# Two-layer mixer, memory attention, dense FFN and routed mixture of experts

A Trainium2 kernel in Tile, and a series of changes to it. Each change is traced through the code, then its result is given.

The kernel runs two layers over 256 tokens: a mixer, attention to a memory, a dense FFN in layer 0 and an eight-expert MoE in layer 1. A Stream loads weight chunks from the SP queue, and ACT and DVE split most parts into a high and a low F32R tile that PE multiplies in several passes. Raw chunks, split tiles, gathered tokens xg and large hidden tiles hl share the slots of tag "r"; a tile gets its slot at its first write, in code order within the tag. In moe, sort() ranks experts by token count and writes which, and weight chunks of places 1 to 7 take their address from which through dynamic. Tile derives the waits that the data needs from the order of reads and writes in the code.

## The inputs

The reference program's inputs, by name, type and shape:

~~~text
x: float32 [1, 256, 1024]
mem: float32 [1, 256, 1024]
norm_mix_g: float32 [2, 1024]
w_in: float32 [2, 1024, 2368]
conv_a_w: float32 [2, 31, 384]
conv_a_b: float32 [2, 384]
ln_a_g: float32 [2, 384]
ln_a_b: float32 [2, 384]
conv_b_w: float32 [2, 3, 320]
ln_c_g: float32 [2, 320]
ln_c_b: float32 [2, 320]
gmlp_ws: float32 [2, 5, 128, 128]
gmlp_b: float32 [2, 5, 128]
mix_out_g: float32 [2, 1024]
w_mix_out: float32 [2, 1024, 1024]
norm_x_g: float32 [2, 1024]
norm_mem_g: float32 [2, 1024]
w_xq: float32 [2, 1024, 1024]
w_xkv: float32 [2, 1024, 2048]
w_xo: float32 [2, 1024, 1024]
norm_ffn_g: float32 [2, 1024]
ffn_w_gate: float32 [1, 1024, 2816]
ffn_w_up: float32 [1, 1024, 2816]
ffn_w_down: float32 [1, 2816, 1024]
moe_router: float32 [1, 1024, 8]
moe_w_gate: float32 [1, 8, 1024, 3584]
moe_w_up: float32 [1, 8, 1024, 3584]
moe_w_down: float32 [1, 8, 3584, 1024]
norm_final_g: float32 [1024]
~~~

## The kernel

This version passes the check below. Parts that the changes do not touch are left out, as marked.

~~~python
import contextlib
import numpy as np
import concourse.bass as bass
from concourse import mybir
F32 = mybir.dt.float32
F32R = mybir.dt.float32r
BF16 = mybir.dt.bfloat16
I32 = mybir.dt.int32
AF = mybir.ActivationFunctionType
OP = mybir.AluOpType
AX = mybir.AxisListType
SP_ = mybir.EngineType.SP
P = 128
D = 1024
S = 256
NT = S // P
KC = D // P
AW, BW, CW = 384, 320, 320
AK, BK = 31, 3
HEADS = 4
FF = 2816
NE = 8
FE = 3584
EPS = 1e-6
RSQRT_SEED = 1597463007.0
C_MIX, C_X, C_MEM, C_FFN, C_OUT = 0, 8, 16, 24, 32
C_AW, C_AB, C_BW, C_GB = 40, 133, 136, 145
NCC = 150
KORD = [6, 7, 4, 5, 3, 0, 1, 2]
ORDER = ["L 13 s b k a 4 k 5 k m 8 g 11 r k k 41 k 68 k 30 x t k 183 v1000 v8 33",
         "7 b s a k k k 4 m g 23 k k r k 42 k 86 v 31 t 14 v4 66"]
TAPS = [(3, 4, 1), (3, 4, 2)]
SCALE_A = [1, 1]
ATTEND = ["q0 q1 S0 q2 S1 T0 q3 O0 T1 S2 S3 O1.T2.T3.O2.O3.",
          "q0 q1 S0 q2 T0 S1 q3 T1 O0 S2 S3 O1..T2 T3.O2 O3.."]
FULL = ["1111111110001100", "0110001111101100"]
SPL = [(j * 512, min(512, FF - j * 512)) for j in range((FF + 511) // 512)]
KEPT = 3
R_BUFS = 22
M_BUFS = 8
SPLIT_BUFS, SPLIT_AHEAD = 3, 3
WIDE_BUFS, WIDE_AHEAD = 5, 8
WIDE_LOAD = 7
HALF = 64
SMALL = 4
LEAD = 3
NJ = FE // 512
SMALL_BUFS = 24
def trunk(tc, x, xt_in, mem, mt_in, wa, wb, wc, wl0, wk1, wl1, wff, wmoe, cc, tk, moec, ident_d, gfin, out):
    nc = tc.nc
    PE, ACT, DVE, POOL = nc.tensor, nc.scalar, nc.vector, nc.gpsimd
    with contextlib.ExitStack() as c:
        c.enter_context(tc.manual_schedule())
        cp = c.enter_context(tc.tile_pool(name="cp", bufs=1))
        rp = c.enter_context(tc.tile_pool(name="rp", bufs=R_BUFS))
        mp = c.enter_context(tc.tile_pool(name="mp", bufs=M_BUFS))
        sp = c.enter_context(tc.tile_pool(name="sp", bufs=SMALL_BUFS))
        pp = c.enter_context(tc.tile_pool(name="pp", bufs=8, space=bass.MemoryType.PSUM))
        n_ = [0]
        def nm(s):
            n_[0] += 1
            return f"{s}{n_[0]}"
        def R(shape, dt=F32, s="r"):
            return rp.tile(shape, dt, name=nm(s), tag="r")
        def M(shape, dt=F32, s="m"):
            return mp.tile(shape, dt, name=nm(s), tag="m")
        def T(shape, dt=F32):
            return sp.tile(shape, dt, name=nm("t"), tag="t")
        def mm(s="mm"):
            return pp.tile([P, 512], F32, name=nm(s), tag="mm")
        h = [cp.tile([P, D], F32, name=f"h{t}") for t in range(NT)]
        ident = cp.tile([P, P], F32, name="ident")
        cct = cp.tile([P, 2 * NCC], F32, name="cct")
        warm = sp.tile([P, 1], F32, name="warm", tag="t")
        nc.gpsimd.memset(warm, 0.0)
        def table(f):
            ACT.activation(warm, warm, f)
        table(AF.Sigmoid)
        xraw = R([P, KC, S], s="xr")
        def load_first():
            nc.sync.dma_start(out=cct, in_=cc)
            for k0, k1 in ((0, 2), (2, 4), (4, 8)):
                nc.sync.dma_start(out=xraw[:, k0:k1], in_=xt_in[:, k0:k1])
        def load_rest():
            nc.sync.dma_start(out=h[0], in_=x[0:P, :])
            nc.sync.dma_start(out=h[1], in_=x[P:S, :])
            nc.sync.dma_start(out=ident, in_=ident_d)
        def col(l, i, n=1):
            return cct[:, l * NCC + i:l * NCC + i + n]
        bg = []
        def pop(n):
            while n and bg:
                q = bg.pop(0)
                q.pop(0)()
                if q:
                    bg.append(q)
                n -= 1
        class Stream:
            def __init__(self, srcs, ahead):
                self.src = srcs
                self.parts = [(i, j, w, f) for i, (_, w, full) in enumerate(srcs) for j, f in enumerate(full)]
                self.ahead = ahead
                self.raw, self.split, self.nd, self.ns, self.i = {}, {}, 0, 0, 0
                self.tiles = {}
                self.wide = False
            def dma(self, upto, then=None):
                while self.nd < min(upto, len(self.src)):
                    a, w, full = self.src[self.nd]
                    n = len(full)
                    r = R([P, n * w], s="w")
                    if callable(a):
# ... lines 112 to 114 left out
                    else:
                        for j in range(n):
                            nc.sync.dma_start(out=r[:, j * w:(j + 1) * w], in_=a[:, j * w:(j + 1) * w])
                            if then and j == 0:
                                then()
                    self.raw[self.nd] = r
                    self.nd += 1
            def do_split(self):
                c, j, w, full = self.parts[self.ns]
                self.dma(c + 1)
                if full:
                    self.split[self.ns] = self.raw[c][:, j * w:(j + 1) * w]
                    self.ns += 1
                    self.dma(c + self.ahead)
                    return
                n = len(self.src[c][2])
                if c not in self.tiles:
                    self.tiles = {c: (R([P, n * w], F32R, s="hi"),
                                      R([P, n * w], F32R, s="lo"))}
                hi, lo = self.tiles[c]
                m = n - j if self.wide else 1
                ws = slice(j * w, (j + m) * w)
                r = self.raw[c][:, ws]
                ACT.activation(hi[:, ws], r, AF.Copy)
                DVE.tensor_tensor(lo[:, ws], r, hi[:, ws].bitcast(F32), op=OP.subtract)
                for i in range(j, j + m):
                    ws = slice(i * w, (i + 1) * w)
                    self.split[self.ns] = hi[:, ws], lo[:, ws]
                    self.ns += 1
                self.dma(c + self.ahead)
            def get(self, held=0):
                i = self.i
                c0 = self.parts[i - held][0]
                ahead, bufs = (WIDE_AHEAD, WIDE_BUFS) if self.wide else (SPLIT_AHEAD, SPLIT_BUFS)
                while self.ns < min(i + 1 + ahead, len(self.parts)) and self.parts[self.ns][0] < c0 + bufs:
                    self.do_split()
                self.i += 1
                return self.split.pop(i)
            def many(self, n):
                return [self.get(held=j) for j in range(n)]
        def mm3(ps, ah, al, bh, bl, start, stop):
            PE.matmul(ps, ah, bh, start=start, stop=False)
            PE.matmul(ps, ah, bl, start=False, stop=False)
            PE.matmul(ps, al, bh, start=False, stop=stop)
        def tok(t):
            return slice(t * P, (t + 1) * P)
        def rsqrt(v, n):
# ... lines 162 to 177 left out
        class Rms:
            def __init__(self, src):
                self.src = src
                self.nt = len(src)
                self.ss = T([P, self.nt, 2])
            def sq(self, t, n):
                src = self.src[t][:, n * 512:(n + 1) * 512]
                ACT.activation(M([P, 512], BF16, s="jk"), src, AF.Square, accum_out=self.ss[:, t, n:n + 1])
            def r(self):
                v = T([P, self.nt])
                DVE.tensor_tensor(v, self.ss[:, :, 0], self.ss[:, :, 1], op=OP.add)
                DVE.tensor_scalar(v, v, 1.0 / D, EPS, op0=OP.mult, op1=OP.add)
                return rsqrt(v, self.nt)
            def all(self):
                for t in range(self.nt):
                    for n in range(2):
                        self.sq(t, n)
                return self.r()
        def evict_hl(hi, lo, ps):
            ACT.activation(hi, ps, AF.Copy)
            DVE.tensor_tensor(lo, ps, hi.bitcast(F32), op=OP.subtract)
        def evict_bank(items):
            for hi, lo, ps, g in items:
                ACT.activation(hi, ps, AF.Copy, scale=g)
            for hi, lo, ps, g in items:
                DVE.scalar_tensor_tensor(lo, ps, g, hi.bitcast(F32), op0=OP.mult, op1=OP.subtract)
        class XT:
            def __init__(self, s="xt"):
                self.t = [R([P, 2, 4, S], F32R, s=s) for _ in range(2)]
            def hi(self, k, sl=slice(None)):
                return self.t[k // 4][:, 0, k % 4, sl]
            def lo(self, k, sl=slice(None)):
                return self.t[k // 4][:, 1, k % 4, sl]
        def transpose_in(xt, xs, l, gcol, ks):
            for k0 in range(0, len(ks), 2):
                kk = ks[k0:k0 + 2]
                ps = mm().rearrange("p (k s) -> p k s", k=2)
                for j, k in enumerate(kk):
                    for t in range(NT):
                        PE.transpose(ps[:, j, tok(t)], xs[:, t, k * P:(k + 1) * P], ident)
                evict_bank([(xt.hi(k), xt.lo(k), ps[:, j, :], col(l, gcol + k)) for j, k in enumerate(kk)])
        class Norm:
            def __init__(self, l, gcol, split=True, more=()):
                self.l, self.g, self.split = l, gcol, split
                self.xt = XT() if split else None
                self.xf = None if split else R([P, KC, S], s="xf")
                self.rms = Rms(h + list(more))
            def T(self, t, k0s=(0, 4)):
                for k0 in k0s:
# ... lines 227 to 231 left out
                    if self.split:
                        evict_bank([(self.xt.hi(k, tok(t)), self.xt.lo(k, tok(t)), p_, g) for k, p_, g in src])
                    else:
                        for k, p_, g in src:
                            if k0:
                                ev = lambda k=k, p_=p_, g=g: DVE.tensor_scalar(
                                    self.xf[:, k, tok(t)], p_, g, None, op0=OP.mult)
                                if t:
# ... lines 240 to 244 left out
            def load(self, raw, k0, k1):
                ks = range(k0, k1)
                gs = [col(self.l, self.g + k) for k in ks]
                for k, g in zip(ks, gs):
                    ACT.activation(self.xt.hi(k), raw[:, k, :], AF.Copy, scale=g)
                for k, g in zip(ks, gs):
                    DVE.scalar_tensor_tensor(self.xt.lo(k), raw[:, k, :], g, self.xt.hi(k).bitcast(F32),
                                             op0=OP.mult, op1=OP.subtract)
            def stats(self):
                self.rms.sq(1, 1)
                self.r = self.rms.r()
        def proj_cm(st, xt, ps):
            wh, wl = st.get()
            for k in range(KC):
                w = slice(k * P, (k + 1) * P)
                mm3(ps, wh[:, w], wl[:, w], xt.hi(k), xt.lo(k), k == 0, k == KC - 1)
        def residual(accs, t, n):
            w = slice(n * 512, (n + 1) * 512)
            DVE.tensor_tensor(h[t][:, w], accs[t][n], h[t][:, w], op=OP.add)
        def out_parts(parts, ks, accs, src, first, last, nxt):
            for t in range(NT):
                for n in range(2):
                    w = slice(n * 512, (n + 1) * 512)
                    for i, k in enumerate(ks):
                        a, b = src(k, t)
                        mm3(accs[t][n], a, b, parts[i][0][:, w], parts[i][1][:, w],
                            first and i == 0, last and i == len(ks) - 1)
                    if last:
                        residual(accs, t, n)
                        if t == 1 and n == 0:
                            nxt.T(0)
                        if (t, n) != (1, 1):
                            nxt.rms.sq(t, n)
        def banks():
            return [[mm("acc") for _ in range(2)] for _ in range(NT)]
        def project_out(st, order, src, nxt, hook):
            accs = banks()
            for i, k in enumerate(order[:-3]):
                hook(i)
                out_parts([st.get()], [k], accs, src, i == 0, False, None)
            hook(KC - 3)
            out_parts(st.many(3), order[-3:], accs, src, False, True, nxt)
        mct = cp.tile([P, 256], F32, name="mct")
        rb = mct[:, 0:S]
        class MemRms:
            def load(self):
                self.m = R([P, NT, D], s="mem")
                nc.sync.dma_start(out=self.m, in_=mem.rearrange("(t p) d -> p t d", p=P))
            def rows(self):
                return [self.m[:, t, :] for t in range(NT)]
# ... lines 295 to 300 left out
            def spread(self):
                ps = mm()
                for t in range(NT):
                    PE.matmul(ps[:, tok(t)], self.one, self.d[:, t, :], start=True, stop=True)
                ACT.activation(rb, ps[:, 0:S], AF.Copy)
        mr = MemRms()
        class KV:
# ... lines 308 to 314 left out
            def keep_load(self, c):
                self.raw = R([P, 2, 1024], s="w")
                nc.sync.dma_start(out=self.raw, in_=wl1[c].rearrange("p (j w) -> p j w", j=2))
# ... lines 318 to 323 left out
            def load(self):
                self.mt = R([P, KC, S], s="mt")
                nc.sync.dma_start(out=self.mt, in_=mt_in)
# ... lines 327 to 352 left out
            def split_m(self, halves=(0, 1)):
                if halves[0] == 0:
                    self.ms = XT("ms")
                for i in halves:
# ... lines 357 to 359 left out
                    DVE.tensor_tensor(t[:, 1], src, t[:, 0].bitcast(F32), op=OP.subtract)
            def v_head(self, st, mid=None):
                hd = self.nv
                self.nv += 1
# ... lines 364 to 380 left out
            def kh(self, hd, d, i):
                return self.k[hd // 2][:, i, hd % 2, d, :]
            def vh(self, hd, m, d, i):
                return self.v[hd // 2][:, i, hd % 2, m, d * P:(d + 1) * P]
# ... lines 385 to 399 left out
        def mixer(l, st, kv, norm, start):
# ... lines 401 to 405 left out
            def load_tk():
                nc.sync.dma_start(out=tkt, in_=tk[l])
                nc.gpsimd.memset(wst[64:128, :, 0:64], 0.0)
# ... lines 409 to 417 left out
            def rr(t):
                return norm.r[:, t:t + 1]
# ... lines 420 to 475 left out
            def ln(dst, src, g, b, on_dve):
# ... lines 477 to 493 left out
                def affine(t):
                    DVE.tensor_tensor(dst[t], dst[t], g, op=OP.mult)
                    DVE.tensor_tensor(dst[t], dst[t], b, op=OP.add)
                return stats, affine
            def group_rms(c0, n, on_act):
                ng = n // 64
                ss = T([P, NT * ng])
# ... lines 501 to 547 left out
            def c_gate():
                for t in range(NT):
                    u = y[:, t, AW + BW:]
                    DVE.tensor_tensor(u, cm[t], u, op=OP.mult)
                sq_bc(5, 10)
            yt = XT()
            st_c, af_c = ln(cv, cv, lncg, lncb, 0)
            def affine_c():
                for t in range(NT):
                    af_c(t)
# ... lines 558 to 657 left out
            def osrc(k, t):
                hd, d = k // 2, k % 2
                return tuple(o[hd // 2][:, i, hd % 2, d, tok(t)] for i in range(2))
            acts = {"q": qproj, "S": scores, "T": p_transpose, "O": values}
            parts = ATTEND[l].split(".")
            def hook(i):
                for w in parts[i].split():
                    if w == "S0" and l == 0:
                        mr.spread()
                    acts[w[0]](int(w[1]))
            project_out(st, list(range(KC)), osrc, nxt, hook)
        later = []
        def pe_later(n=1):
            for _ in range(n):
                if later:
                    later.pop(0)()
        class Step:
            ahead = before = mid = nxt = half = done = None
        def up(st, s, accs, mid=None):
            np_ = s.w // 128
            per = 1024 // s.w
            def part(i, wh, wl, t):
                for j in range(per):
                    k = i * per + j
                    w = slice(j * s.w, (j + 1) * s.w)
                    a, b = s.x(k, t)
                    mm3(accs[t][:, 0:s.w], a, b, wh[:, w], wl[:, w], k == 0, k == KC - 1)
            if mid:
                parts = st.many(np_)
                for t in range(NT):
                    for i in range(np_):
                        part(i, *parts[i], t)
                        if t == 0 and i == np_ // 2 - 1:
                            mid()
            else:
                for i in range(np_):
                    w = st.get()
                    for t in range(NT):
                        part(i, *w, t)
        def act_T(s):
            s.ah, s.al = [], []
            both = R([P, NT, 2, 512], F32R, s="ah")
            for t in range(NT):
# ... lines 701 to 706 left out
                s.al.append(al)
        def down(st, s, hook=None):
            nf = s.w // P
            if s.first:
                s.box["acc"] = banks()
            accs = s.box["acc"]
            def src(f, t):
                fs = slice(f * P, (f + 1) * P)
                return s.ah[t][:, fs], s.al[t][:, fs]
            if s.nxt:
                out_parts(st.many(nf), list(range(nf)), accs, src, False, True, s.nxt)
                return
            for f in range(nf):
                wh, wl = st.get()
                for t in range(NT):
                    for n in range(2):
                        w = slice(n * 512, (n + 1) * 512)
                        mm3(accs[t][n], *src(f, t), wh[:, w], wl[:, w], s.first and f == 0, False)
                if f == nf // 2 - 1 and hook:
                    hook()
# ... lines 727 to 752 left out
            def first_mid():
                norm.T(1)
                table(AF.Silu)
                norm.stats()
# ... lines 757 to 770 left out
        twice = cp.tile([P, HALF], F32, name="twice")
        tri = cp.tile([P, 2, P], BF16, name="tri")
# ... lines 773 to 779 left out
        def route(norm):
# ... lines 781 to 784 left out
            def logits(t, ks):
                for k in ks:
                    PE.matmul(lp[:, t, :], norm.xf[:, k, tok(t)], rt[:, k, :], start=k == 0, stop=k == KC - 1)
# ... lines 788 to 817 left out
            slot = cp.tile([P, NT, NE], F32, name="slot")
            DVE.scalar_tensor_tensor(slot, pos, 1.0, sel, op0=OP.add, op1=OP.mult)
            comb = cp.tile([P, NT, NE], F32, name="comb")
            nmax = cp.tile([P, 1], I32, name="nmax")
            a, dm, ex, w1, w2 = T([P, NT, NE]), T([P, NT, 1]), T([P, NT]), T([P, NT]), T([P, NT])
            slotp = cp.tile([P, NT, NE], F32, name="slotp")
            combp = cp.tile([P, NT, NE], F32, name="combp")
            which = cp.tile([P, NE], I32, name="which")
            bases = cp.tile([P, NE], F32, name="bases")
            no = NE - 1
            sel7 = cp.tile([P, no, no], F32, name="sel7")
            def permute(dst, src):
# ... lines 830 to 833 left out
                DVE.tensor_reduce(dst[:, :, 1:], m, axis=AX.X, op=OP.add)
            def sort():
                n = T([P, NE])
                DVE.tensor_copy(n, cnt)
                mine = n[:, 1:].unsqueeze(2).to_broadcast([P, no, no])
                other = n[:, 1:].unsqueeze(1).to_broadcast([P, no, no])
                a, b = M([P, no, no], s="so"), M([P, no, no], s="so")
                DVE.tensor_tensor(a, mine, other, op=OP.is_gt)
                DVE.tensor_tensor(b, mine, other, op=OP.is_equal)
                DVE.tensor_tensor(b, b, earlier[:, 1:, 1:], op=OP.mult)
                DVE.tensor_tensor(a, a, b, op=OP.add)
                rk = T([P, no])
                DVE.tensor_reduce(rk, a, axis=AX.X, op=OP.add)
                DVE.tensor_scalar(rk, rk, 1.0, None, op0=OP.add)
                ids = iota[:, 0:no]
                DVE.tensor_tensor(sel7, rk.unsqueeze(1).to_broadcast([P, no, no]),
                                  ids.unsqueeze(2).to_broadcast([P, no, no]), op=OP.is_equal)
                DVE.tensor_tensor(a, sel7, ids.unsqueeze(1).to_broadcast([P, no, no]), op=OP.mult)
                wf = T([P, no])
                DVE.tensor_reduce(wf, a, axis=AX.X, op=OP.add)
                DVE.tensor_copy(which[:, 1:], wf)
                permute(slotp, slot)
                DVE.tensor_scalar(bases[:, 1:], rk, SMALL + 0.5, float(P - HALF), op0=OP.is_gt, op1=OP.mult)
                DVE.tensor_scalar(bases[:, 1:], bases[:, 1:], float(HALF), None, op0=OP.add)
                nc.gpsimd.memset(bases[:, 0:1], float(P))
                DVE.tensor_tensor(a[:, 0, :], sel7[:, SMALL - 1, :], n[:, 1:], op=OP.mult)
                mx = T([P, 2])
                DVE.tensor_reduce(mx[:, 0:1], a[:, 0, :], axis=AX.X, op=OP.add)
                DVE.tensor_scalar(mx[:, 0:1], mx[:, 0:1], float(P - HALF), None, op0=OP.add)
                DVE.tensor_reduce(mx[:, 1:2], n, axis=AX.X, op=OP.max)
                DVE.tensor_tensor(mx[:, 0:1], mx[:, 0:1], mx[:, 1:2], op=OP.max)
                DVE.tensor_copy(nmax, mx[:, 0:1])
            def weights():
                POOL.tensor_scalar(one, rank, 0.5, None, op0=OP.is_lt)
                POOL.tensor_tensor(two, sel, one, op=OP.subtract)
                POOL.tensor_tensor(a, two, one, op=OP.subtract)
                POOL.tensor_tensor(a, a, lg, op=OP.mult)
                for w in (4, 2):
                    POOL.tensor_tensor(a[:, :, 0:w], a[:, :, 0:w], a[:, :, w:2 * w], op=OP.add)
                POOL.tensor_tensor(dm, a[:, :, 0:1], a[:, :, 1:2], op=OP.add)
                for t in range(NT):
                    ACT.activation(ex[:, t:t + 1], dm[:, t, :], AF.Exp, scale=r[:, t:t + 1])
                table(AF.Silu)
            def combine():
# ... lines 878 to 884 left out
                permute(combp, comb)
            return (slot, comb, slotp, combp, which, bases, nmax, r, []), weights, sort, combine
        class Final:
            def load(self):
                self.x, self.g = R([P, NT, D], s="fin"), R([P, D], s="gf")
                nc.sync.dma_start(out=self.g, in_=gfin)
                self.rms = Rms(h)
            def r(self):
# ... lines 893 to 901 left out
                return y
            def all(self, part):
                for t, n in ((0, 0), (1, 0), (0, 1), (1, 1)):
                    part(t, n)
                    self.rms.sq(t, n)
                r = self.r()
                for t in range(NT):
                    for n in range(2):
                        w = slice(n * 512, (n + 1) * 512)
                        x = self.x[:, t, w]
                        DVE.scalar_tensor_tensor(x, h[t][:, w], r[:, t:t + 1], self.g[:, w], op0=OP.mult, op1=OP.mult)
                        nc.sync.dma_start(out=out[t * P:(t + 1) * P, w], in_=x)
        class Place:
            def __init__(self, run, i, small):
                self.run, self.i, self.small = run, i, small
                self.n = HALF if small else P
            def gather(self):
                i, n = self.i, self.n
                slot, r, src = self.run.slot, self.run.r, self.run.src
                def one_hot():
                    self.pg = M([P, NT, n], s="pg")
                    self.back_ = M([P, NT, P], s="pb")
                    for t in range(NT):
                        DVE.tensor_scalar(self.pg[:, t, :], iota[:, 0:n], slot[:, t, i:i + 1], r[:, t:t + 1],
                                          op0=OP.is_equal, op1=OP.mult)
                    for t in range(NT):
                        q = P // n
                        DVE.tensor_scalar(self.back_[:, t, :].rearrange("p (q n) -> p q n", q=q),
                                          iota[:, 0:n].unsqueeze(1).to_broadcast([P, q, n]),
                                          slot[:, t, i:i + 1], None, op0=OP.is_equal)
                    self.xg = R([P, KC, 2, n], F32R, s="xg")
                def block(k0):
                    m = 512 // n
                    ps = mm()
                    for j in range(m):
                        kk = slice((k0 + j) * P, (k0 + j + 1) * P)
                        for t in range(NT):
                            PE.matmul(ps[:, j * n:(j + 1) * n], src(t)[:, kk], self.pg[:, t, :],
                                      start=t == 0, stop=t == NT - 1)
                    evict_bank([(self.xg[:, k0 + j, 0], self.xg[:, k0 + j, 1], ps[:, j * n:(j + 1) * n],
                                 col(1, C_FFN + k0 + j)) for j in range(m)])
                def back():
                    ps = mm()
                    for t in range(NT):
                        PE.transpose(ps[:, tok(t)], self.back_[:, t, :], ident)
                    self.scat = M([P, S], F32R, s="sc")
                    ACT.activation(self.scat, ps[:, 0:S], AF.Copy)
                return [one_hot] + [lambda k=k: block(k) for k in range(0, KC, 512 // n)] + [back]
            def prepare(self):
                first, *rest = self.gather()
                first()
                later.extend(rest)
            def half(self, n, acc):
# ... lines 955 to 957 left out
                evict_hl(self.y[:, 0, w], self.y[:, 1, w], acc)
            def part(self, t, n):
                ps = mm()
                w = slice(n * 512, (n + 1) * 512)
                sc = self.scat[:, tok(t)]
                PE.matmul(ps, sc, self.y[:, 0, w], start=True, stop=False)
                PE.matmul(ps, sc, self.y[:, 1, w], start=False, stop=True)
                DVE.scalar_tensor_tensor(h[t][:, w], ps, self.run.comb[:, t, self.i:self.i + 1], h[t][:, w],
                                         op0=OP.mult, op1=OP.add)
            def done(self):
                later.append(lambda: None)
                for n in range(2):
                    for t in range(NT):
                        later.append(lambda t=t, n=n: self.part(t, n))
        class Block:
            def __init__(self, st, place, j):
                self.st, self.place, self.first, self.last = st, place, j == 0, j == NJ - 1
                self.small = place.small
            def product(self, x, out, items, first, last):
                if self.small:
                    ops = [(x[:, f].rearrange("p i s -> p (i s)"), it[i]) for i in range(2) for f, *it in items]
                else:
                    ops = [(x[:, f, i], w) for f, wh, wl in items for i, w in ((0, wh), (0, wl), (1, wh))]
                for i, (a, w) in enumerate(ops):
                    PE.matmul(out, a, w, start=first and i == 0, stop=last and i == len(ops) - 1)
            def up(self, out, mid=None):
                for c in range(2):
                    if c and mid:
                        mid()
                    items = []
                    for i, (wh, wl) in enumerate(self.st.many(2)):
                        items += [(4 * c + 2 * i + q, wh[:, q * 512:(q + 1) * 512], wl[:, q * 512:(q + 1) * 512])
                                  for q in range(2)]
                    self.product(self.place.xg, out, items, c == 0, c == 1)
            def copy(self, ps):
                m = M([P, 512], s="gu")
                ACT.activation(m, ps, AF.Copy)
                return m
            def turn(self, m):
                n = self.place.n
                ps = mm()
                for f in range(4):
                    w = m[:, f * P:(f + 1) * P]
                    if self.small:
                        PE.matmul(ps[:, f * n:(f + 1) * n], w, twice, start=True, stop=True)
                    else:
                        PE.transpose(ps[:, f * n:(f + 1) * n], w, ident)
                return ps[:, 0:4 * n]
            def gate(self):
                g = mm()
                self.up(g)
                if self.small:
                    self.g = self.copy(g)
                else:
                    self.a = M([P, 512], s="a")
                    ACT.activation(self.a, g, AF.Silu)
            def value(self, mid=None):
                u = mm()
                self.up(u, mid)
                if self.small:
                    self.u = self.copy(u)
                else:
                    DVE.tensor_tensor(self.a, u, self.a, op=OP.mult)
            def gated(self):
                if self.small:
                    ps = self.turn(self.g)
                    self.a = M([P, 4 * HALF], s="a")
                    ACT.activation(self.a, ps, AF.Silu)
            def hidden(self):
                if self.small:
                    DVE.tensor_tensor(self.a, self.turn(self.u), self.a, op=OP.mult)
                else:
                    self.a = self.turn(self.a)
            def parts(self):
                n = self.place.n
                self.hl = (M if self.small else R)([P, 4, 2, n], F32R, s="hl")
                v = self.a.rearrange("p (f s) -> p f s", f=4)
                hi, lo = self.hl[:, :, 0], self.hl[:, :, 1]
                ACT.activation(hi, v, AF.Copy)
                DVE.tensor_tensor(lo, v, hi.bitcast(F32), op=OP.subtract)
            def down(self, hook=None, end=None):
                p = self.place
                if self.first:
                    p.acc = [mm("acc") for _ in range(2)]
                for c in range(2):
                    parts = self.st.many(2)
                    for n in range(2):
                        w = slice(n * 512, (n + 1) * 512)
                        items = [(2 * c + i, wh[:, w], wl[:, w]) for i, (wh, wl) in enumerate(parts)]
                        self.product(self.hl, p.acc[n], items, self.first and c == 0, self.last and c == 1)
                        if self.last and c == 1:
                            p.half(n, p.acc[n])
                    if c == 0 and hook:
                        hook()
                if self.last:
                    (end or p.done)()
        class Run:
            def __init__(self, slot, comb, r, saved):
                self.slot, self.comb, self.r, self.saved = slot, comb, r, saved
            def src(self, t):
                return self.saved[0][:, t, :] if self.saved else h[t]
            def save(self):
                self.saved.append(R([P, NT, D], s="hs"))
                for t in range(NT):
                    ACT.activation(self.saved[0][:, t, :], h[t], AF.Copy)
            def blocks(self, st, steps, before):
                fin = Final()
                prev = None
                todo = [Block(st, p, j) for p, j in steps]
                for i, b in enumerate(todo):
                    last = i == len(todo) - 1
                    if i in before:
                        before[i]()
                    if last:
                        fin.load()
                    b.gate()
                    pe_later()
                    if prev:
                        prev.hidden()
                    pe_later()
                    b.value(prev and prev.parts)
                    pe_later()
                    b.gated()
                    def hidden():
                        b.hidden()
                        b.parts()
                    if prev:
                        prev.down(hidden if last else None)
                    pe_later()
                    prev = b
                while later:
                    pe_later()
                table(AF.Sqrt)
                prev.down(end=lambda: fin.all(prev.place.part))
        def merged():
            large = [(p, j) for p in [0] + list(range(1 + SMALL, NE)) for j in range(NJ)]
            small = [(p, j) for p in range(1, 1 + SMALL) for j in range(NJ)]
            order = large[:LEAD]
            for i in range(max(len(large) - LEAD, len(small))):
                order += small[i:i + 1] + large[LEAD + i:LEAD + i + 1]
            return order
        def chunks(order, at):
            src = []
            for i, (p, j) in enumerate(order):
                src += [at(p, 6 * j + c) for c in range(4)]
                if i:
                    q, k = order[i - 1]
                    src += [at(q, 6 * k + c) for c in (4, 5)]
            q, k = order[-1]
            src += [at(q, 6 * k + c) for c in (4, 5)]
            return [(a, 1024, (False, False)) for a in src]
        where = {}
        def dynamic(p, i):
            if not p:
                return wmoe[0, i]
            def ap():
                if p not in where:
                    where[p] = nc.values_load(where["tile"][0:1, p:p + 1], engines=[SP_], min_val=1, max_val=NE - 1)
                return wmoe[bass.ds(where[p], 1), i].rearrange("o p w -> (o p) w")
            return ap
        def moe(st, routed, weights, sort, combine):
            slot, comb, slotp, combp, which, bases, nmax, r, saved = routed
            where["tile"] = which
            order = merged()
            run = Run(slotp, combp, r, saved)
            places = [Place(run, p, 1 <= p <= SMALL) for p in range(NE)]
            places[0].run = Run(slot, comb, r, saved)
            st.wide = True
            first = places[0].gather()
            later.append(first.pop())
            later.append(combine)
            for i, f in enumerate(first):
                f()
                if i == 0:
                    for _ in range(2):
                        st.do_split()
                    weights()
                    sort()
            st.ahead = WIDE_LOAD
            before = {}
            at = {x: i for i, x in enumerate(order)}
            def add(i, f):
                before.setdefault(i, []).append(f)
            add(LEAD, run.save)
            for p in range(1, NE):
                add(max(1, at[p, 0] - 3), places[p].prepare)
            run.blocks(st, [(places[p], j) for p, j in order],
                       {i: lambda fs=fs: [f() for f in fs] for i, fs in before.items()})
        def moe_rest(routed):
            slot, comb, slotp, combp, which, bases, nmax, r, saved = routed
            here = T([P, NT, NE])
            DVE.tensor_tensor(here, slot, bases.unsqueeze(1).to_broadcast([P, NT, NE]), op=OP.subtract)
            run = Run(here, comb, r, saved)
            places = [Place(run, p, False) for p in range(NE)]
            order = [(p, j) for p in range(NE) for j in range(NJ)]
            st = Stream(chunks(order, lambda p, i: wmoe[p, i]), WIDE_LOAD)
            st.wide = True
            for f in places[0].gather():
                f()
            run.blocks(st, [(places[p], j) for p, j in order],
                       {NJ * p - 1: places[p].prepare for p in range(1, NE)})
        def seq(a, n, w, full=None):
            full = full or (False,) * (n * a.shape[0])
            return [(a[i], w, full[i * n:(i + 1) * n]) for i in range(a.shape[0])]
        def group(l):
            return seq(wa[l], 2, 1024) + seq(wb[l], 2, 3 * BW) + seq(wc[l], 2, 2 * CW)
        def rest(l, a):
            f = tuple(x == "1" for x in FULL[l])
            n = l * KEPT
            f = f[2 * (l + n):14] + (False,) * 8 + f[14:16] + (False,) * 16
            return seq(a[n:], 2, 1024, f)
        one = (FULL[1][0] == "1",), (FULL[1][1] == "1",)
        st = Stream(group(0) + rest(0, wl0) + seq(wff, 2, 1024) + seq(wk1[0:1], 1, 1024, one[0]) + group(1)
                    + seq(wk1[1:2], 1, 1024, one[1]) + rest(1, wl1) + chunks(merged(), dynamic), 3)
        st.dma(2, load_first)
        load_rest()
# ... lines 1174 to 1176 left out
        def start0():
# ... lines 1178 to 1182 left out
            def stats():
                norm.r = norm.rms.all()
            return stats
        norm = mixer(0, st, kv, norm, start0)
        nxt = Norm(0, C_FFN)
        attention(0, st, kv, norm, nxt)
        st.ahead = 4
        kv1 = KV(1)
        norm, nxt = nxt, Norm(1, C_MIX)
        steps = {0: [kv1.load], 1: [kv1.prep], 2: [kv1.split_m]}
        for c in range(KEPT):
            steps.setdefault(c + 1, []).append(lambda c=c: kv1.keep_load(c))
            steps.setdefault(c + 2, []).insert(0, lambda c=c: kv1.keep_split(c))
        dense_ffn(st, norm, nxt, {i: lambda fs=fs: [f() for f in fs] for i, fs in steps.items()})
        st.ahead = 3
        load_moe()
        norm = nxt
        def start1():
            kv1.k_block(st)
            table(AF.Sigmoid)
            norm.T(1)
            norm.stats()
        norm = mixer(1, st, kv1, norm, start1)
        nxt = Norm(1, C_FFN, split=False)
        attention(1, st, kv1, norm, nxt)
        st.ahead = 6 * LEAD - 4
        routed, *pieces = route(nxt)
        moe(st, routed, *pieces)
        nv = nc.values_load(routed[6][0:1, 0:1], min_val=0, max_val=S)
        with tc.If(nv > P):
            moe_rest(routed)
def _halves(blocks):
    a = np.stack(blocks)
    n = a.shape[0]
    return np.ascontiguousarray(a.reshape(n // 2, 2, P, 1024).transpose(0, 2, 1, 3).reshape(n // 2, P, 2048))
def _cm(w, cols):
    return w[:, cols].reshape(KC, P, P).transpose(1, 0, 2).reshape(P, 1024)
def _groups(a):
# ... lines 1221 to 1225 left out
    out = [ga]
    for c0, n in ((2 * AW, 3 * BW), (2 * AW + 3 * BW, 2 * CW)):
        v = w[:, :, c0:c0 + n]
        out.append(np.ascontiguousarray(
            v.reshape(2, KC // 2, 2, P, n).transpose(0, 1, 3, 2, 4).reshape(2, KC // 2, P, 2 * n)))
    return out
def _dense(l, a):
    def r(o, n):
        return list(range(o, o + n))
# ... lines 1235 to 1248 left out
def _ffn_blocks(wg, wu, wd, spl):
    def up(w, c0, n):
        per = 1024 // n
        b = w[:, c0:c0 + n].reshape(KC // per, per, P, n)
        return [b[i].transpose(1, 0, 2).reshape(P, 1024) for i in range(KC // per)]
    def dn(c0, n):
        return [wd[c0 + f * P:c0 + (f + 1) * P] for f in range(n // P)]
    return [(up(wg, c0, n), up(wu, c0, n), dn(c0, n)) for c0, n in spl]
def _pipeline(steps):
    blocks = []
    prev = None
    for g, u, d in steps:
        blocks += g + u
        if prev is not None:
            blocks += prev
        prev = d
    return blocks + prev
def _layout(a):
    a = {k: np.asarray(v) for k, v in a.items()}
    f = {}
    f["x"] = a["x"][0]
# ... lines 1270 to 1277 left out
    for e in range(NE):
        steps = _ffn_blocks(a["moe_w_gate"][0, e], a["moe_w_up"][0, e], a["moe_w_down"][0, e],
                            [(j * 512, 512) for j in range(NJ)])
        moe.append(_halves([b for s in steps for p in s for b in p]))
    f["wmoe"] = np.stack(moe)
    cc = np.zeros((2, P, NCC), np.float32)
    tk = np.zeros((2, P, 2048), np.float32)
# ... lines 1285 to 1311 left out
_INS = ["x", "x_t", "mem", "mem_t", "wa", "wb", "wc", "wl0", "wk1", "wl1", "wff", "wmoe", "cc", "tk", "moec", "ident", "gfin"]
_OUTS = [((S, D), "float32")]
def kernel(**inputs):
# ... lines 1315 to 1320 left out
    for name in _INS:
        a = np.ascontiguousarray(laid[name])
        arrays[f"in_{name}_dram"] = a
        args.append(nc.dram_tensor(f"in_{name}_dram", a.shape, mybir.dt.from_np(a.dtype), kind="ExternalInput").ap())
    for i, (shape, dtype) in enumerate(_OUTS):
        dt = mybir.dt.from_np(np.dtype(dtype))
        args.append(nc.dram_tensor(f"out_{i}_dram", shape, dt, kind="ExternalOutput").ap())
# ... lines 1328 to 1332 left out
~~~

## The check

Each version is built for the chip and then run in the instruction-level simulator with its race detector on. The run must end, and the outputs must be finite and agree with the reference within bounds. A version can fail by a data race (a PSUM bank conflict among them), a semaphore race, a deadlock, NaN or inf, wrong values, a read of memory that it has not written, or a refusal by the build. The simulator fills memory that was never written with NaN and refuses most reads of bytes that still belong to an earlier tile. Tile gives a tile its slot at its first write; tiles of one tag take their slots in the order in which the code first writes them, while other ready work may be reordered; a deadlock over slots is found when the kernel is built.

## Change 1, to the kernel above

~~~diff
--- before.py
+++ after.py
@@ -35,12 +35,12 @@
           "q0 q1 S0 q2 T0 S1 q3 T1 O0 S2 S3 O1..T2 T3.O2 O3.."]
 FULL = ["1111111110001100", "0110001111101100"]
 SPL = [(j * 512, min(512, FF - j * 512)) for j in range((FF + 511) // 512)]
-KEPT = 3
+KEPT = 2
 R_BUFS = 22
 M_BUFS = 8
 SPLIT_BUFS, SPLIT_AHEAD = 3, 3
 WIDE_BUFS, WIDE_AHEAD = 5, 8
-WIDE_LOAD = 7
+WIDE_LOAD = 5
 HALF = 64
 SMALL = 4
 LEAD = 3
@@ -1205,7 +1205,7 @@
         norm = mixer(1, st, kv1, norm, start1)
         nxt = Norm(1, C_FFN, split=False)
         attention(1, st, kv1, norm, nxt)
-        st.ahead = 6 * LEAD - 4
+        st.ahead = 6 * LEAD - 3
         routed, *pieces = route(nxt)
         moe(st, routed, *pieces)
         nv = nc.values_load(routed[6][0:1, 0:1], min_val=0, max_val=S)
~~~

The change lowers KEPT to 2 and WIDE_LOAD to 5, and raises the load distance set before route from 6 * LEAD - 4 to 6 * LEAD - 3. Two things are to be checked: whether the chunks loaded by the two do_split calls ahead of sort() all have addresses that need no value from which, and whether rest, keep_load and k_block agree on the layer-1 chunks with KEPT at 2.

Number the MoE chunks from 0. `chunks` lists 4 chunks for block (0, 0) and 6 each for (0, 1) and (0, 2), so chunks 0 to 15 have place 0, where `dynamic` returns `wmoe[0, i]`. Chunk 16 is `at(1, 0)`, whose `ap` calls `nc.values_load` on column 1 of which. At the last `st.many(3)` of attention, c0 lies two chunks before chunk 0, so the limit of three chunks lets only chunk 0 be split early. In moe the stream is wide: the first `st.do_split()` takes chunk 1 and calls dma(1 + 15), the second takes chunk 2 and calls dma(2 + 15). A bound of 17 includes chunk 16. Both calls stand before `sort()`, whose `DVE.tensor_copy(which[:, 1:], wf)` is the first write of that column. No earlier write exists to wait for, so the load reads unwritten bytes of which.

With KEPT at 2, `a[n:]` starts at wl1[2] and the flags at f[6], while the loop over `range(KEPT)` keeps wl1[0] and wl1[1]. Chunks and flags stay aligned, so the read of which alone stops the version.

Verdict: it reads memory that it has not written, or goes out of bounds.

Result: the version read memory that it had not written, or went out of bounds.

~~~text
RuntimeError: Attempt to read data for sbuf tensor which_5674 (id: 594) accessed memory that's uninitialized
~~~

## Change 2, to the kernel above

This one passes the check and is taken as given; some later changes start from it.

~~~diff
--- before.py
+++ after.py
@@ -35,12 +35,12 @@
           "q0 q1 S0 q2 T0 S1 q3 T1 O0 S2 S3 O1..T2 T3.O2 O3.."]
 FULL = ["1111111110001100", "0110001111101100"]
 SPL = [(j * 512, min(512, FF - j * 512)) for j in range((FF + 511) // 512)]
-KEPT = 3
+KEPT = 2
 R_BUFS = 22
 M_BUFS = 8
 SPLIT_BUFS, SPLIT_AHEAD = 3, 3
 WIDE_BUFS, WIDE_AHEAD = 5, 8
-WIDE_LOAD = 7
+WIDE_LOAD = 5
 HALF = 64
 SMALL = 4
 LEAD = 3
@@ -145,8 +145,8 @@
             def get(self, held=0):
                 i = self.i
                 c0 = self.parts[i - held][0]
-                ahead, bufs = (WIDE_AHEAD, WIDE_BUFS) if self.wide else (SPLIT_AHEAD, SPLIT_BUFS)
-                while self.ns < min(i + 1 + ahead, len(self.parts)) and self.parts[self.ns][0] < c0 + bufs:
+                while (self.ns < min(i + 1 + SPLIT_AHEAD, len(self.parts))
+                       and self.parts[self.ns][0] < c0 + SPLIT_BUFS):
                     self.do_split()
                 self.i += 1
                 return self.split.pop(i)
~~~

## Change 3, on top of change 2

~~~diff
--- before.py
+++ after.py
@@ -145,8 +145,8 @@
             def get(self, held=0):
                 i = self.i
                 c0 = self.parts[i - held][0]
-                while (self.ns < min(i + 1 + SPLIT_AHEAD, len(self.parts))
-                       and self.parts[self.ns][0] < c0 + SPLIT_BUFS):
+                ahead, bufs = (WIDE_AHEAD, WIDE_BUFS) if self.wide else (SPLIT_AHEAD, SPLIT_BUFS)
+                while self.ns < min(i + 1 + ahead, len(self.parts)) and self.parts[self.ns][0] < c0 + bufs:
                     self.do_split()
                 self.i += 1
                 return self.split.pop(i)
@@ -1122,7 +1122,6 @@
             run = Run(slotp, combp, r, saved)
             places = [Place(run, p, 1 <= p <= SMALL) for p in range(NE)]
             places[0].run = Run(slot, comb, r, saved)
-            st.wide = True
             first = places[0].gather()
             later.append(first.pop())
             later.append(combine)
@@ -1133,7 +1132,7 @@
                         st.do_split()
                     weights()
                     sort()
-            st.ahead = WIDE_LOAD
+            st.ahead = R_BUFS - 10
             before = {}
             at = {x: i for i, x in enumerate(order)}
             def add(i, f):
~~~

The change restores the wide window in get, stops moe from setting st.wide, and sets the load distance after sort to R_BUFS - 10. Two things are to be checked: whether 22 slots of tag "r" hold twelve raw chunks beside the split tiles, xg, hl, saved and the Final tiles without a circular wait, and whether do_split's part-by-part path keeps each chunk's hi and lo complete for many(2).

With st.wide false, get on this stream uses three chunks. At `many(2)` on chunk c0, splitting reaches part 0 of c0 + 2, so three hi/lo pairs take 6 slots and dma(c0 + 2 + 12) leaves twelve raw chunks, c0 + 2 to c0 + 13. Prepared places start at positions 9, 23, 37 and 1, 14, 28, 42, so at most three xg live together. When value asks for a large hl, both value chunks are already split and xg is written, so PE can use and free them. What must stay is one pair, twelve raws, three xg and the saved tile: 18, and hl is the 19th of 22. Final loads at the last block, where the stream has run out of chunks to add. Before sort() both do_split calls work on chunk 1, so dma(1 + 14) ends at chunk 14, place 0.

`self.tiles` is replaced only when c changes, and parts are split in index order. Part 1 therefore finds the hi and lo of part 0 and fills its own columns. The loop reaches i + 4 before `self.split.pop(i)`, so both halves are written for `many(2)`.

Verdict: it passes the check.

Result: the version passed the check.

## Change 4, on top of change 3

~~~diff
--- before.py
+++ after.py
@@ -54,6 +54,7 @@
         cp = c.enter_context(tc.tile_pool(name="cp", bufs=1))
         rp = c.enter_context(tc.tile_pool(name="rp", bufs=R_BUFS))
         mp = c.enter_context(tc.tile_pool(name="mp", bufs=M_BUFS))
+        hp = c.enter_context(tc.tile_pool(name="hp", bufs=SPLIT_BUFS))
         sp = c.enter_context(tc.tile_pool(name="sp", bufs=SMALL_BUFS))
         pp = c.enter_context(tc.tile_pool(name="pp", bufs=8, space=bass.MemoryType.PSUM))
         n_ = [0]
@@ -1122,6 +1123,7 @@
             run = Run(slotp, combp, r, saved)
             places = [Place(run, p, 1 <= p <= SMALL) for p in range(NE)]
             places[0].run = Run(slot, comb, r, saved)
+            st.wide = True
             first = places[0].gather()
             later.append(first.pop())
             later.append(combine)
@@ -1132,7 +1134,7 @@
                         st.do_split()
                     weights()
                     sort()
-            st.ahead = R_BUFS - 10
+            st.ahead = WIDE_LOAD
             before = {}
             at = {x: i for i, x in enumerate(order)}
             def add(i, f):
~~~

The change adds a pool hp from which no tile is taken, sets st.wide in moe again, and returns the load distance after sort to WIDE_LOAD, here 5. Two things are to be checked: whether the build accepts hp with no tiles and leaves the other pools enough SBUF, and whether a load distance of 5 supplies every raw chunk that the WIDE_BUFS window splits without a slot deadlock.

The pool hp is opened with `bufs=SPLIT_BUFS`, but no line calls `hp.tile`. Slots belong to tags and are sized by the tiles of a tag; hp has neither, so it reserves no SBUF. The 22 "r" slots, the "m" slots and the constants keep the room they had, and the ExitStack closes hp with the rest.

After a chunk c is split, dma(c + 5) loads four beyond it, and `self.dma(c + 1)` at the head of do_split guarantees c itself. While the window ends at c0 + 4, five pairs take 10 slots and raws c0 + 4 to c0 + 8 five more. Three xg, the saved tile and one large hl make 20 of 22. At the start the distance 14 has left chunks 0 to 2 split, 3 to 15 raw and xg written, 20 slots. Splitting chunks 3 and 4 at the first get would need 23. Chunk 0's matmuls have hi, lo and xg already, so PE frees two slots and the wait ends. Those early loads stop at 2 + 14 = 16, so at chunk 15, and none reads which.

Verdict: it passes the check.

Result: the version passed the check.

## Change 5, to the kernel above

~~~diff
--- before.py
+++ after.py
@@ -1150,7 +1150,7 @@
             run = Run(here, comb, r, saved)
             places = [Place(run, p, False) for p in range(NE)]
             order = [(p, j) for p in range(NE) for j in range(NJ)]
-            st = Stream(chunks(order, lambda p, i: wmoe[p, i]), WIDE_LOAD)
+            st = Stream(chunks(order, lambda p, i: wmoe[p, i]), R_BUFS - 7)
             st.wide = True
             for f in places[0].gather():
                 f()
@@ -1205,7 +1205,7 @@
         norm = mixer(1, st, kv1, norm, start1)
         nxt = Norm(1, C_FFN, split=False)
         attention(1, st, kv1, norm, nxt)
-        st.ahead = 6 * LEAD - 4
+        st.ahead = R_BUFS - 2
         routed, *pieces = route(nxt)
         moe(st, routed, *pieces)
         nv = nc.values_load(routed[6][0:1, 0:1], min_val=0, max_val=S)
~~~

The change raises two load distances: moe_rest's Stream goes from WIDE_LOAD to R_BUFS - 7, and the one set before route goes to R_BUFS - 2. Two things are to be checked: whether moe_rest's fifteen raw chunks fit the "r" slots beside the split tiles, xg and hl without a deadlock, and whether every chunk loaded by the do_split calls before sort() avoids reading which.

In moe_rest five chunks are split and dma(c + 15) keeps fourteen raw beyond them. When block 1 wants hl, pairs 8, 9 and 10 (6 slots), raws 11 to 24 (14), xg and the saved tile hold 22, and down on chunks 8 and 9 needs that hl. This does not fit either, but moe comes earlier in the code.

In moe, chunk 0 is split and chunks 1 and 2 are loaded on entry. The first `st.do_split()` splits chunk 1, then `self.dma(c + self.ahead)` asks for chunks up to 1 + 20 - 1 = 20. Pairs 0 and 1 hold 4 slots, and raws 2 to 19 hold 18, so all 22 are taken and raw chunk 20 waits. The pairs are freed by block 0's gate matmuls, which read xg. That xg is first written in block(0), after chunk 20 in the order of the tag. Each raw is freed by its split, whose hi and lo also come after chunk 20. Nothing can release a slot.

Chunks 16 to 19 also take their address from which before `sort()`, a second fault that only a run would meet; the build ends first.

Verdict: it deadlocks.

Result: the version deadlocked.

~~~text
DeadlockException: Deadlock detected!
Tile w793_5770 (needed by I-5771, InstDMACopy from kernel.py::114) is waiting for a slot of tag 'r' of pool 'rp' (bufs=22); all of that tag's slots are held by hi741_5553, hi774_5722, lo742_5554, lo775_5723, w743_5557, w776_5726, w777_5728, w778_5730, w779_5732, w780_5734, w781_5736, w782_5738, w783_5740, w784_5742, w785_5744, w786_5746, w787_5748, w788_5750, w789_5752, w790_5764, w791_5766, w792_5768.
If the tiles on a line above must be live at the same time, raise bufs= for their tag or give some of them another tag.
  line 1328, in kernel: with _tile.TileContext(nc) as tc:
~~~

## Change 6, on top of change 2

~~~diff
--- before.py
+++ after.py
@@ -40,7 +40,7 @@
 M_BUFS = 8
 SPLIT_BUFS, SPLIT_AHEAD = 3, 3
 WIDE_BUFS, WIDE_AHEAD = 5, 8
-WIDE_LOAD = 5
+WIDE_LOAD = 7
 HALF = 64
 SMALL = 4
 LEAD = 3
~~~

The change raises WIDE_LOAD from 5 to 7, while get keeps the SPLIT_AHEAD and SPLIT_BUFS window for every stream. Two things are to be checked: whether raw chunks loaded seven ahead fit the 22 "r" slots beside the split tiles, xg, hl, saved and the Final tiles without a circular wait, and whether every load using dynamic after the switch to WIDE_LOAD follows sort's write of which.

The window of get ends at chunk c0 + 2, so three hi/lo pairs hold 6 slots. Splitting c0 + 2 calls dma(c0 + 2 + 7), which leaves raws c0 + 3 to c0 + 8, and c0 + 2 itself until its split has run: 7 slots. Places are prepared at positions 9, 23, 37 and 1, 14, 28, 42, so at most three xg live at once. With the saved tile and one large hl the sum is 18, and the two Final tiles bring it to 20 of 22. At the start, chunks 0 to 2 are split, 3 to 15 raw and xg written, 20 slots; the pair of chunk 3 makes exactly 22, and each later split frees a raw while the matmuls of earlier chunks free their pairs.

Chunks 0 to 15 belong to place 0 and have fixed addresses. The two do_split calls before `sort()` run with distance 14 and end at dma(2 + 14), chunk 15. `st.ahead = WIDE_LOAD` follows sort, and chunk 16 is first asked for when chunk 10 is split, inside run.blocks. Its `nc.values_load` of column 1 then stands after `DVE.tensor_copy(which[:, 1:], wf)`, and Tile makes the read wait for it.

Verdict: it passes the check.

Result: the version passed the check.
